# A change to a kernel

A Trainium2 kernel in Tile. Each change is traced through the code before it is run; then its result is given, and at the end why.

## The inputs

From the reference program:

~~~python
D_MODEL = 1024
BATCH = 1
SEQ = 512
DEPTH = 2
CHUNK = 64
Q_BLOCK = 128
N_A_LAYERS = DEPTH // 2
N_B_LAYERS = DEPTH - N_A_LAYERS
SSM_GROUP = 16
N_GROUPS = D_MODEL // SSM_GROUP
SSM_STATE = 64
HEAD_DIM = 64
N_HEADS = D_MODEL // HEAD_DIM
D_FF = 2816
CONV_W = 3
EPS = 1e-6
DT_MIN = 1e-3
DT_MAX = 1e-1
kernel_name = "yoco_s5_stickbreak_hybrid"
_drawn_inputs = setup_inputs
def setup_inputs(seed: int = 0) -> dict:
    key = jax.random.key(seed)
    ks = iter(jax.random.split(key, 32))
    def nrm(shape, scale):
        return scale * jax.random.normal(next(ks), shape, jnp.float32)
    def gain(shape):
        return 1.0 + nrm(shape, 0.02)
    d, f = D_MODEL, D_FF
    na, nb = N_A_LAYERS, N_B_LAYERS
    G, P, H = N_GROUPS, SSM_STATE, SSM_GROUP
    n_idx = jnp.arange(P, dtype=jnp.float32)
    x = nrm((BATCH, SEQ, d), 1.0)
    a_norm = gain((na, d))
    a_w_in = nrm((na, d, d), d ** -0.5)
    a_lam_re = -0.5 + nrm((na, G, P), 0.01)
    a_lam_im = math.pi * n_idx + nrm((na, G, P), 0.01)
    a_b_re = nrm((na, G, P, H), (2 * H) ** -0.5)
    a_b_im = nrm((na, G, P, H), (2 * H) ** -0.5)
    a_c_re = nrm((na, G, H, P), P ** -0.5)
    a_c_im = nrm((na, G, H, P), P ** -0.5)
    a_d = nrm((na, d), 1.0)
    a_log_dt = jax.random.uniform(next(ks), (na, G), jnp.float32, math.log(DT_MIN), math.log(DT_MAX))
    a_w_glu = nrm((na, d, 2 * d), d ** -0.5)
    kv_norm = gain((d,))
    w_kv = nrm((d, 2 * d), d ** -0.5)
    k_norm = gain((HEAD_DIM,))
    b_norm = gain((nb, d))
    b_w_q = nrm((nb, d, d), d ** -0.5)
    b_q_norm = gain((nb, HEAD_DIM))
    b_w_o = nrm((nb, d, d), d ** -0.5)
    ffn_norm = gain((DEPTH, d))
    ffn_w_up = nrm((DEPTH, d, 2 * f), d ** -0.5)
    ffn_conv_w = nrm((DEPTH, CONV_W, f), CONV_W ** -0.5)
    ffn_conv_b = nrm((DEPTH, f), 0.02)
    ffn_w_down = nrm((DEPTH, f, d), f ** -0.5)
    return {"x": x, "a_norm": a_norm, "a_w_in": a_w_in, "a_lam_re": a_lam_re, "a_lam_im": a_lam_im,
            "a_b_re": a_b_re, "a_b_im": a_b_im, "a_c_re": a_c_re, "a_c_im": a_c_im, "a_d": a_d,
            "a_log_dt": a_log_dt, "a_w_glu": a_w_glu, "kv_norm": kv_norm, "w_kv": w_kv, "k_norm": k_norm,
            "b_norm": b_norm, "b_w_q": b_w_q, "b_q_norm": b_q_norm, "b_w_o": b_w_o,
            "ffn_norm": ffn_norm, "ffn_w_up": ffn_w_up, "ffn_conv_w": ffn_conv_w,
            "ffn_conv_b": ffn_conv_b, "ffn_w_down": ffn_w_down}
def setup_inputs(seed=0):
    import zlib
    import numpy as np
    out = dict(_drawn_inputs(seed))
    spreads = {}
    factors = {'a_norm': 5.938,
     'a_lam_re': 8.0,
     'kv_norm': 5.124,
     'k_norm': 8.0,
     'b_norm': 8.0,
     'b_q_norm': 8.0,
     'ffn_norm': 2.875,
     'ffn_conv_b': 4.198}
    for name, (base, spread) in spreads.items():
        noise = np.random.default_rng([zlib.crc32(name.encode()), seed]).standard_normal(out[name].shape)
        drawn = base * np.exp(spread * noise) if base else spread * noise
        out[name] = __import__('jax').numpy.asarray(drawn.astype(out[name].dtype))
    for name, factor in factors.items():
        out[name] = (out[name] * factor).astype(out[name].dtype)
    return out
~~~

## The kernel

This version passes the check below. Parts that the changes do not touch are left out, as marked.

~~~python
import math
from contextlib import ExitStack
import concourse.bass as bass
import concourse.tile as tile
from concourse import mybir
from concourse.masks import make_identity
F32 = mybir.dt.float32
F32R = mybir.dt.float32r
BF16 = mybir.dt.bfloat16
AF = mybir.ActivationFunctionType
ALU = mybir.AluOpType
PSUM = bass.MemoryType.PSUM
P = 128
T = 512
D = 1024
DC = D // P
FF = 2816
FC = FF // P
NH = 16
HD = 64
EPS = 1e-6
LINE = 16
def lined(make, shape, dt, **kw):
    n = math.prod(shape[1:])
    if n % LINE == 0:
        return make(shape, dt, **kw)
    t = make([shape[0], -(-n // LINE) * LINE], dt, **kw)[:, :n]
    return t if len(shape) == 2 else t.rearrange("p (a b) -> p a b", b=shape[2])
SQ_DVE = (True, False, True)
class Env:
    def __init__(self, ctx, tc):
        self.tc = tc
        self.nc = tc.nc
        self.sb = ctx.enter_context(tc.tile_pool(name="sb", bufs=1))
        self.pp = ctx.enter_context(tc.tile_pool(name="pp", bufs=1, space=PSUM))
# ... lines 36 to 38 left out
        self.ident = self.tile([P, P], F32, "ident")
        make_identity(nc, self.ident)
        self.ones = self.tile([P, P], F32, "ones")
        nc.vector.memset(self.ones, 1.0)
        self.epst = self.tile([P, 1], F32, "epst")
        nc.vector.memset(self.epst, EPS)
        self.h = self.tile([P, DC, T], F32, "hT")
        self.hT = [self.h[:, i] for i in range(DC)]
    def tile(self, shape, dt, tag, bufs=1):
        self.n += 1
        return lined(self.sb.tile, shape, dt, name=f"t{self.n}_{tag}", tag=tag, bufs=bufs)
    def scope(self, name):
        return self.tc.tile_pool(name=name, bufs=1, reuse_waits="tile")
    def pt(self, pool, shape, dt, tag, bufs=1):
        self.n += 1
        return lined(pool.tile, shape, dt, name=f"p{self.n}_{tag}", tag=tag, bufs=bufs)
    def bank(self, i=None):
        if i is None:
            i = self.bi
            self.bi = (self.bi + 1) % 8
        self.n += 1
        return self.pp.tile([P, T], F32, name=f"b{self.n}_{i}", tag=f"b{i}", bufs=1)
class WStream:
    RAW, OUT = 3, 3
    def __init__(self, env, plan):
        self.e = env
        self.plan = plan
        self.raw = {}
        self.half = {}
        self.done = {}
        self.ld = 0
        self.sp = 0
        self.i = 0
        self.look = self.OUT - 1
    def _load(self, i):
        ap, nk, nc_, gain = self.plan[i][:4]
        t = self.e.tile([P, nk, nc_], F32, "wraw", self.RAW)
        self.e.nc.sync.dma_start(t, ap.rearrange("(k p) c -> p k c", p=P))
        self.raw[i] = t
    def ahead(self, n):
        while self.ld < n:
            self._load(self.ld)
            self.ld += 1
    def split(self, n):
        while self.sp < n:
            self.high(self.sp)
            self.low(self.sp)
    def high(self, i):
        e, nc = self.e, self.e.nc
        ap, nk, nc_, gain = self.plan[i][:4]
        t = self.raw.pop(i)
        hi = e.tile([P, nk, nc_], F32R, "whi", self.OUT)
        if gain is None:
            nc.scalar.copy(hi, t)
        else:
            for k in range(nk):
                nc.scalar.activation(hi[:, k], t[:, k], AF.Copy, scale=gain[:, k : k + 1])
        self.half[i] = t, hi
    def low(self, i):
        e, nc = self.e, self.e.nc
        ap, nk, nc_, gain = self.plan[i][:4]
        eng = nc.gpsimd if len(self.plan[i]) > 4 and self.plan[i][4] else nc.vector
        t, hi = self.half.pop(i)
        lo = e.tile([P, nk, nc_], F32R, "wlo", self.OUT)
        if gain is None:
# ... lines 104 to 111 left out
    def take(self):
        i = self.i
        self.i += 1
        n = len(self.plan)
        while self.ld < min(n, i + self.look + self.RAW - 1):
            if self.ld - self.sp >= self.RAW:
                self.split(self.sp + 1)
            self.ahead(self.ld + 1)
        self.split(min(n, i + self.look))
        return self.done.pop(i)
def split_x(e, srcs, gain, tag="x"):
    nc = e.nc
    hi = [e.tile([P, T], F32R, f"{tag}hi{i}") for i in range(len(srcs))]
    lo = [e.tile([P, T], F32R, f"{tag}lo{i}") for i in range(len(srcs))]
    for i, s in enumerate(srcs):
        split_one(e, s, hi[i], lo[i], None if gain is None else gain[:, i : i + 1])
    return hi, lo
def split_one(e, s, hi, lo, gain=None):
    nc = e.nc
    if gain is None:
        nc.scalar.copy(hi, s)
        nc.vector.tensor_tensor(out=lo, in0=s, in1=hi, op=ALU.subtract)
    else:
        nc.scalar.activation(hi, s, AF.Copy, scale=gain)
        nc.vector.scalar_tensor_tensor(out=lo, in0=s, scalar=gain, in1=hi, op0=ALU.mult, op1=ALU.subtract)
def exp_ln_tables(e):
    nc = e.nc
    e.tc.keep_in_program_order(nc.scalar.add_instruction(
        mybir.InstLoadActFuncSet(name=nc.get_next_instruction_name(), act_func_set_id=6, ins=[], outs=[])))
def rsqrt_act(e, out, ms, shape, tag):
    nc = e.nc
    y = e.tile(shape, F32, f"{tag}y")
    t = e.tile(shape, F32, f"{tag}t")
    nc.scalar.activation(y, ms, AF.Ln)
    nc.scalar.activation(y, y, AF.Exp, scale=-0.5)
    nc.vector.tensor_tensor(out=t, in0=y, in1=y, op=ALU.mult)
    nc.vector.scalar_tensor_tensor(out=t, in0=t, scalar=-0.5, in1=ms, op0=ALU.mult, op1=ALU.mult)
    nc.vector.scalar_tensor_tensor(out=out, in0=t, scalar=1.5, in1=y, op0=ALU.add, op1=ALU.mult)
def rsqrt(*args):
    for _ in rsqrt_steps(*args):
        pass
def rsqrt_steps(e, out, ms, shape, tag):
    v = e.nc.vector
    i = e.tile(shape, mybir.dt.int32, f"{tag}i")
    t = e.tile(shape, F32, f"{tag}t")
    yield v.tensor_scalar(
        out=i, in0=ms.bitcast(mybir.dt.int32), scalar1=-0.5, scalar2=1597463007.0, op0=ALU.mult, op1=ALU.add)
    y = i.bitcast(F32)
    for k in range(4):
        yield v.tensor_tensor(out=t, in0=y, in1=y, op=ALU.mult)
        yield v.scalar_tensor_tensor(out=t, in0=t, scalar=-0.5, in1=ms, op0=ALU.mult, op1=ALU.mult)
        o = out if k == 3 else y
        yield v.scalar_tensor_tensor(out=o, in0=t, scalar=1.5, in1=y, op0=ALU.add, op1=ALU.mult)
def sum_sq(e, pool, srcs, v=True):
    nc = e.nc
    acc = e.pt(pool, [P, T], F32, "ssacc")
    for i, s in enumerate(srcs):
        t = e.pt(pool, [P, T], F32, "sstmp", 2) if i else acc
        nc.scalar.activation(t, s, AF.Square)
        if i:
            (nc.vector if v else nc.gpsimd).tensor_tensor(out=acc, in0=acc, in1=t, op=ALU.add)
    return acc
def rstd_cols(e, acc, bank=None):
    nc = e.nc
    ps = e.bank(bank)
    for tb in range(4):
        nc.tensor.matmul(ps[:, tb : tb + 1], acc[:, tb * P : (tb + 1) * P], e.ones[:, 0:1], start=True, stop=True)
    ms = e.tile([P, 4], F32, "rsms")
    nc.vector.tensor_scalar(out=ms, in0=ps[:, 0:4], scalar1=1.0 / D, scalar2=EPS, op0=ALU.mult, op1=ALU.add)
    r = e.tile([P, 4], F32, "rstd4", 2)
    rsqrt(e, r, ms, [P, 4], "rs")
    return r
def rstd_rows(e, pool, r, bank=None):
    nc = e.nc
    dg = e.pt(pool, [P, 4, P], F32, "fv", 2)
    for tb in range(4):
        nc.vector.tensor_scalar(out=dg[:, tb], in0=e.ident, scalar1=r[:, tb : tb + 1], scalar2=None, op0=ALU.mult)
    ps = e.bank(bank)
    nc.tensor.matmul(ps, e.ones, dg.rearrange("p a b -> p (a b)"), start=True, stop=True)
    out = e.pt(pool, [P, T], F32, "rsrow")
    nc.scalar.copy(out, ps)
    return out
def mm3(nc, ps, whi, wlo, xhi, xlo, start, stop):
    nc.tensor.matmul(ps, whi, xhi, start=start, stop=False)
    nc.tensor.matmul(ps, whi, xlo, start=False, stop=False)
    nc.tensor.matmul(ps, wlo, xhi, start=False, stop=stop)
def fm_chunk(e, ws, ps, pieces, xhi, xlo):
    k = 0
    tot = sum(pieces)
    for nk in pieces:
        whi, wlo = ws.take()
        for j in range(nk):
            mm3(e.nc, ps, whi[:, j], wlo[:, j], xhi[k], xlo[k], k == 0, k == tot - 1)
            k += 1
# ... lines 206 to 221 left out
LAST_DOWN = ((2, 3, 6, 7), (4, 5, 0, 1))
TURN_H = (3, 6, 9, 12)
def turn_h(e, i):
    pss = [e.bank(6 + j) for j in range(2)]
    for j, ps in enumerate(pss):
        for tb in range(4):
            c = slice(tb * P, (tb + 1) * P)
            e.nc.tensor.transpose(ps[:, c], e.hT[2 * i + j][:, c], e.ident)
    for j, ps in enumerate(pss):
        e.nc.scalar.copy(e.hT[2 * i + j], ps)
def ffn(e, ws, gain, cw, cb, out=None):
    nc = e.nc
# ... lines 234 to 292 left out
def attn_plan(w_kv, w_q, gkv, gb):
    plan = []
    for g in range(4):
        for w, c0, gain in ((w_kv, 0, gkv), (w_q, 0, gb), (w_kv, D, gkv)):
            for k in (0, 4):
                plan.append((w[k * P : (k + 4) * P, c0 + g * 256 : c0 + (g + 1) * 256], 4, 256, gain[:, k : k + 4]))
    return plan
def wo_plan(w_o):
    plan = []
    for a, b in WO_PARTS[:-1]:
        n = D // (b - a)
        plan += [(w_o[a * P : b * P, c : c + n], b - a, n, None) for c in range(0, D, n)]
    return plan + [(w_o[i * P : (i + 1) * P], 1, D, None) for i in range(*WO_PARTS[-1])]
def attn_consts(e, pool):
    nc = e.nc
    c = {}
    c["identr"] = e.pt(pool, [P, P], F32R, "identr")
    nc.vector.tensor_copy(c["identr"], e.ident)
    c["edge"] = e.pt(pool, [P, T], F32, "edge")
    nc.gpsimd.memset(c["edge"], 0.0)
    nc.gpsimd.affine_select(
        out=c["edge"], in_=c["edge"], compare_op=ALU.not_equal, fill=1.0, base=T - P - 1, pattern=[[-1, T]],
        channel_multiplier=1)
    return c
MAIN_RATIO = 0.792
WO_RATIO = 0.743
TURNS = tuple((head, kind) for head in range(2) for kind in ("k", "q"))
PAIR = (
# ... lines 321 to 323 left out
LAST_BANKS = 6
DIRECT = 4
WO_PARTS = ((0, 4), (4, 6), (6, 8))
ZB = 3
WB = 7
SB = 1
RB = 2
KB = 1
class Attention:
# ... lines 333 to 351 left out
    def t(self, shape, dt, tag, bufs=1):
        self.e.n += 1
        return lined(self.pool.tile, shape, dt, name=f"a{self.e.n}_{tag}", tag=tag, bufs=bufs)
    def project(self, g):
        e, nc, ws = self.e, self.nc, self.ws
        for i, kind in enumerate(("k", "q", "v")):
# ... lines 358 to 377 left out
            else:
                raw = self.t([P, 16, HD], F32, "raw", RB)
                for b in range(2):
                    nc.scalar.copy(raw[:, 8 * b : 8 * b + 8].rearrange("p a b -> p (a b)"), pss[b])
                kh = self.t([P, 16, HD], F32, "kh", KB)
                nc.scalar.activation(kh, raw, AF.Square)
                ms = self.t([P, 4, 4], F32, "hms")
                flat = lambda t: t.rearrange("p a b -> p (a b)")
                nc.vector.tensor_reduce(out=flat(ms), in_=kh, axis=mybir.AxisListType.X, op=ALU.add)
                nc.vector.tensor_tensor(
                    out=ms, in0=ms, in1=self.r4sq.unsqueeze(2).broadcast_to([P, 4, 4]), op=ALU.mult)
                nc.vector.tensor_scalar(out=ms, in0=ms, scalar1=EPS, scalar2=None, op0=ALU.add)
                f = self.t([P, 4, 4], F32, "hf")
                rsqrt(e, flat(f), flat(ms), [P, 16], "hr")
                nc.vector.tensor_tensor(
                    out=f, in0=f, in1=self.r4.unsqueeze(2).broadcast_to([P, 4, 4]), op=ALU.mult)
                kh = self.t([P, 16, HD], F32, "kh", KB)
                nc.vector.tensor_tensor(
                    out=kh, in0=raw, in1=flat(f).unsqueeze(2).broadcast_to([P, 16, HD]), op=ALU.mult)
                if kind == "q":
                    nc.gpsimd.tensor_tensor(
                        out=kh, in0=kh, in1=self.grow.unsqueeze(1).broadcast_to([P, 16, HD]), op=ALU.mult)
                ks = self.t([P, 16, 2, HD], F32R, f"{kind}s", SB)
                nc.scalar.copy(ks[:, :, 0], kh)
                nc.vector.tensor_tensor(out=ks[:, :, 1], in0=kh, in1=ks[:, :, 0], op=ALU.subtract)
                self.st[g, kind] = ks
            yield
    def zbank(self):
        b = self.e.bank(2 + self.zb % ZB)
        self.zb += 1
        return b
    def tbank(self):
        b = self.e.bank((5, 7)[self.tb % 2])
        self.tb += 1
        return b
    def steps(self, pair):
# ... lines 414 to 417 left out
        def tr(hh, kind):
# ... lines 419 to 424 left out
            if kind == "q":
                q[hh] = self.t([P, T], F32R, "fmq", 4)
                nc.scalar.copy(q[hh], ps)
            else:
                a, b = (t[:, P:] for t in self.kpad[h])
                nc.vector.tensor_copy(a, ps)
                nc.scalar.copy(b[:HD], ps[HD:])
                nc.vector.tensor_copy(b[HD:], ps[:HD])
        def z(ps, o, hh, qb, start):
            lo = o - P if qb == 0 else o
            k0 = 0 if qb == 0 else P
            n = max((qb + 1) * P, 256)
            h = (2 * pair + hh) % 4
            for i, k in enumerate(self.kpad[h]):
                nc.tensor.matmul(
                    ps[:, lo : lo + n], q[hh][:, qb * P : (qb + 1) * P], k[:, k0 : k0 + n],
                    start=start and i == 0, stop=i == 1, skip_group_check=True)
# ... lines 442 to 464 left out
        def tstep(u):
# ... lines 466 to 475 left out
            for i in order:
                hh, qb, kb = blocks[i]
                v, o = place[hh, qb]
                o += kb * P
                m = nc.tensor.transpose(ps[:, i * P : (i + 1) * P], w[v][:, o : o + P], e.ident)
                if i != order[0]:
                    e.tc.keep_in_program_order(m)
            wt[u] = self.t([P, T], F32, "wt", 4)
            nc.scalar.copy(wt[u], ps)
        pv = []
        def pvmm(hh, kb, u, o, first=False, last=False, pin=True):
            if not pv:
                pv.append(e.bank(6))
            n = T - kb * P
            h = (2 * pair + hh) % 4
            m = nc.tensor.matmul(
                pv[0][hh * HD : (hh + 1) * HD, kb * P :], self.v[g][:, kb, h * HD : (h + 1) * HD], wt[u][:, o : o + n],
                start=first, stop=last, skip_group_check=True)
            if pin:
                e.tc.keep_in_program_order(m)
        def pstep(u):
# ... lines 497 to 504 left out
            else:
# ... lines 506 to 511 left out
                else:
                    hi, lo = (e.tile([P, T], F32R, f"x{n}{pair}") for n in ("hi", "lo"))
# ... lines 514 to 516 left out
    def schedule(self):
        S = {0: self.steps(0)}
# ... lines 519 to 534 left out
def wo_part(e, ws, o, pairs, last):
# ... lines 536 to 538 left out
    def add(d, ps):
        nc.vector.tensor_tensor(out=e.hT[d], in0=ps, in1=e.hT[d], op=ALU.add)
    if not last:
        for i in pairs:
# ... lines 543 to 545 left out
            hi[i] = e.tile([P, T], F32R, f"xhi{i}")
            lo[i] = e.tile([P, T], F32R, f"xlo{i}")
# ... lines 548 to 552 left out
                ps = e.bank(d % 2)
                col = slice((d - c) * P, (d - c + 1) * P)
                for j, i in enumerate(pairs):
                    mm3(nc, ps, whi[:, j, col], wlo[:, j, col], hi[i], lo[i], j == 0, j == len(pairs) - 1)
                    yield
                add(d, ps)
    else:
        w = {}
        for d0, d1 in ((0, LAST_BANKS), (LAST_BANKS, DC)):
            pss = [e.bank(d) for d in range(d0, d1)]
            for j, i in enumerate(pairs):
                if i not in w:
                    while i >= len(o):
                        yield
                    hi[i], lo[i] = o[i]
                    w[i] = ws.take()
                whi, wlo = w[i]
                for d, ps in zip(range(d0, d1), pss):
                    col = slice(d * P, (d + 1) * P)
                    mm3(nc, ps, whi[:, 0, col], wlo[:, 0, col], hi[i], lo[i], j == 0, j == len(pairs) - 1)
                    yield
                    if j == len(pairs) - 1:
                        add(d, ps)
def attention(e, ws, grow, r4=None):
    nc = e.nc
    with e.tc.tile_pool(name="attn", bufs=1, reuse_waits="tile") as pool:
        xhi, xlo = split_x(e, e.hT, None)
        if r4 is None:
            r4 = rstd_cols(e, sum_sq(e, pool, e.hT, False), 7)
        c = attn_consts(e, pool)
        a = Attention(e, pool, ws, c, grow, xhi, xlo, r4)
        for _ in a.project(0):
            pass
        side = a.schedule()
        n = main = 0
        for g in range(1, 4):
            for _ in a.project(g):
                main += 1
                while n < main * MAIN_RATIO:
                    next(side, None)
                    n += 1
        n = main = 0
        for lo, hi in WO_PARTS:
            last = hi == DC
            while len(a.o) < (lo + 1 if last else hi):
                next(side)
            for _ in wo_part(e, ws, a.o, range(lo, hi), last):
                main += 1
                while n < main * WO_RATIO:
                    next(side, None)
                    n += 1
G = 64
NP = 32
L = 8
C = T // L
TWO_PI = 2.0 * math.pi
INV_2PI = 1.0 / TWO_PI
MAGIC = 12582912.0
PI_A = 6.28125
PI_B = 0.0019350051879882812
PI_C = TWO_PI - PI_A - PI_B
PI_LIM = 3.1415925
GLU_PASSES = ((0, 4, 256), (4, 4, 256))
WIN_POOL = (1, 4)
ROT_POOL = 2
TAB_BUFS = 1
START_MANUAL = {mybir.EngineType.PE, mybir.EngineType.Activation, mybir.EngineType.DVE}
START = (
    "warm 4", "chain 20", "warm 6", "gains", "sq 0", "chain 1", "sq 1", "x 0", "sq 3", "high 0", "chain 9", "x 1",
    "x 2", "whi 0", "low 0", "high 1", "chain 2", "sq 2", "hT 1", "hT 0", "high 2", "x 3", "x 4", "wlo 0",
    "chain 5", "p 1", "chain 4", "low 1", "chain 1", "low 2", "chain 4", "high 3", "p 1", "x 5", "sq 7", "low 3",
    "p 3", "chain 7", "whi 1", "high 4", "high 5", "hT 2", "wlo 1", "low 4", "p 1", "hT 3", "x 6", "p 2", "x 7",
    "chain 10", "sq 5", "high 6", "sq 4", "sq 6", "high 7", "low 5", "hT 4", "bc", "p 1", "low 6", "st0", "whi 2",
    "chain 4", "p 3", "low 7", "hT 6", "hT 5", "st 1", "alt 3", "bc", "alt 3", "bc", "alt 1", "p 3",
    "alt 20", "wlo 2", "look 2", "p 1", "bc", "alt 1", "hT 7",
)
ST_BANK = 6
EXP_BANK = 7
G_BANK = 7
LAG_BANKS = ((1, 1), (6, 6), (6, 6), (6, 6))
P_BANKS = ((0, 1), (6, 0), (0, 1), (0, 1))
BC_BANKS = (4, 5, 4, 5)
X_BANKS = (2, 3, 4, 5, 6, 7, 2, 3)
GLU_POOL = (True, False)
ORDER = (
    10, "turn 0 0", 1, "weights 0 0", "weights 0 1", "rotations 0", 3, "vectors 0", "turn_weights 0 0", "lags 0 0",
    "turn_weights 0 1", 1, "turn_lags 0 0", "turn 0 1", "outs 0 1", "inject 0 0", "inject 0 1", "states 0", "lags 0 1",
    "weights 1 0", 1, "turn_lags 0 1", 3, "toeplitz 0 0", 1, "outs 0 0", 3, "toeplitz 0 1", 5, "turn 1 0", "turn 1 1",
    "output 0 0", "weights 1 1", 1, "outs 1 0", "output 0 1", "rotations 1", "turn_output 0 0", "outs 1 1",
    "turn_weights 1 0", 1, "turn_output 0 1", "turn_weights 1 1", "inject 1 0", "inject 1 1", "states 1", "lags 1 0",
    1, "vectors 1", "turn_lags 1 0", "lags 1 1", 2, "weights 2 0", "turn_lags 1 1", "toeplitz 1 0", "toeplitz 1 1", 9,
    "turn 2 0", "turn 2 1", "output 1 0", 2, "turn_weights 2 0", "output 1 1", "weights 2 1", "outs 2 0",
    "turn_output 1 0", "rotations 2", 1, "turn_output 1 1", "outs 2 1", "turn_weights 2 1", "inject 2 0", "inject 2 1",
    "states 2", "lags 2 0", 2, "vectors 2", "weights 3 0", "turn_lags 2 0", "lags 2 1", 2, "turn 3 0", "vectors 3",
    "turn_lags 2 1", "toeplitz 2 0", "toeplitz 2 1", "turn 3 1", 6, "weights 3 1", "output 2 0", 2, "turn_weights 3 0",
    "output 2 1", "outs 3 0", "rotations 3", 2, "turn_output 2 0", "turn_weights 3 1", "outs 3 1", "inject 3 0",
    "inject 3 1", "states 3", 2, "turn_output 2 1", "lags 3 0", 2, "turn_lags 3 0", "lags 3 1", 4, "turn_lags 3 1",
    "toeplitz 3 0", "toeplitz 3 1", 12, "output 3 0", 4, "turn_output 3 0", "output 3 1", 4, "turn_output 3 1",
)
def win_plan(w_in):
    return [(w_in[k * P : (k + 4) * P, q * 256 : (q + 1) * 256], 4, 256, None, (q, k) > WIN_POOL) for q in range(4) for k in (0, 4)]
def glu_plan(w_glu):
    return [
        (w_glu[k * P : (k + nk) * P, c0 + c : c0 + c + n], nk, n, None, GLU_POOL[i])
        for i, (k, nk, n) in enumerate(GLU_PASSES) for c in range(0, D, n) for c0 in (D, 0)]
def flat(t):
    n = len(t.shape) - 1
    names = "abcd"[:n]
    return t.rearrange(f"p {' '.join(names)} -> p ({' '.join(names)})")
def rev_angle(e, pool, r, ang, shape, tag):
    v = e.nc.vector
    n = e.pt(pool, shape, F32, f"{tag}n")
    yield v.tensor_scalar(out=n, in0=ang, scalar1=INV_2PI, scalar2=MAGIC, op0=ALU.mult, op1=ALU.add)
    yield v.tensor_scalar(out=n, in0=n, scalar1=-MAGIC, scalar2=None, op0=ALU.add)
    src = ang
    for c in (PI_A, PI_B, PI_C):
        yield v.scalar_tensor_tensor(out=r, in0=n, scalar=-c, in1=src, op0=ALU.mult, op1=ALU.add)
        src = r
    yield v.tensor_scalar(out=r, in0=r, scalar1=PI_LIM, scalar2=-PI_LIM, op0=ALU.min, op1=ALU.max)
def exact_exp(e, pool, out, x, shape, tag, bank=None):
    v = e.nc.vector
    if bank is None:
        c = e.pt(pool, shape, F32, f"{tag}c")
    else:
        c = e.bank(bank)[:, 0 : shape[1] * shape[2]].rearrange("p (a b) -> p a b", a=shape[1])
    n = e.pt(pool, shape, F32, f"{tag}n")
    r = e.pt(pool, shape, F32, f"{tag}r")
    i = e.pt(pool, shape, mybir.dt.int32, f"{tag}i")
    yield v.tensor_scalar(out=c, in0=x, scalar1=-87.0, scalar2=88.0, op0=ALU.max, op1=ALU.min)
    yield v.tensor_scalar(out=n, in0=c, scalar1=1.0 / math.log(2.0), scalar2=MAGIC, op0=ALU.mult, op1=ALU.add)
    yield v.tensor_scalar(out=n, in0=n, scalar1=-MAGIC, scalar2=None, op0=ALU.add)
    hi = 0.693145751953125
    yield v.scalar_tensor_tensor(out=r, in0=n, scalar=-hi, in1=c, op0=ALU.mult, op1=ALU.add)
    yield v.tensor_scalar(out=i, in0=n, scalar1=127.0, scalar2=8388608.0, op0=ALU.add, op1=ALU.mult)
    yield v.scalar_tensor_tensor(out=r, in0=n, scalar=hi - math.log(2.0), in1=r, op0=ALU.mult, op1=ALU.add)
    yield v.tensor_scalar(out=c, in0=r, scalar1=1.0 / 5040.0, scalar2=None, op0=ALU.mult)
    for k in (720.0, 120.0, 24.0, 6.0, 2.0, 1.0):
        yield v.scalar_tensor_tensor(out=c, in0=c, scalar=1.0 / k, in1=r, op0=ALU.add, op1=ALU.mult)
    yield v.scalar_tensor_tensor(out=out, in0=c, scalar=1.0, in1=i.bitcast(F32), op0=ALU.add, op1=ALU.mult)
def cmul_steps(eng, tmp, o_re, o_im, a, b):
    for o, x, y, op in ((o_re, 0, 1, ALU.subtract), (o_im, 1, 0, ALU.add)):
        t1, t2 = tmp()
        yield eng.tensor_tensor(out=t1, in0=a[0], in1=b[x], op=ALU.mult)
        yield eng.tensor_tensor(out=t2, in0=a[1], in1=b[y], op=ALU.mult)
        yield eng.tensor_tensor(out=o, in0=t1, in1=t2, op=op)
def cmul(*args):
    run(cmul_steps(*args))
def run(steps):
    for _ in steps:
        pass
def alternate(*chains):
    chains = list(chains)
    while chains:
        for c in list(chains):
            try:
                yield next(c)
            except StopIteration:
                chains.remove(c)
class S5:
    def __init__(self, e, pool, ws):
        self.e, self.nc, self.pool, self.ws = e, e.nc, pool, ws
        self.kt, self.w1, self.up, self.u, self.tab, self.pv, self.gl, self.part, self.ktt = ({} for _ in range(9))
        self.ghi, self.glo = [], []
    def t(self, shape, dt, tag, bufs=1):
        return self.e.pt(self.pool, shape, dt, tag, bufs)
    def load(self, tmp, a_norm, x, lam_re, lam_im, log_dt, b_re, b_im, c_re, c_im, a_d):
        e, nc = self.e, self.nc
        self.slab = e.pt(tmp, [P, 2048], F32, "slab")
        self.xt = [e.pt(tmp, [P, D], F32, f"xt{j}") for j in range(4)]
        nrow = self.nrow = e.pt(tmp, [2 * DC, P], F32, "nrow")
        rows = self.rows = e.pt(tmp, [P, P], F32, "rows")
        ldt = self.ldt = e.pt(tmp, [96, 2], F32, "ldt")
        dma = nc.sync.dma_start
        dma(ldt[64:96], log_dt.rearrange("(q a) -> q a", a=2))
        dma(rows[0:32], lam_re.rearrange("(q a) p -> q (a p)", a=2))
        dma(rows[32:64], lam_im.rearrange("(q a) p -> q (a p)", a=2))
        xv = x.rearrange("(m i) d -> i m d", i=4)
# ... lines 730 to 745 left out
    def consts(self, tmp):
        e, nc = self.e, self.nc
        self.eye = self.t([P, 16], F32, "eye")
        nc.vector.tensor_reduce(
            out=self.eye, in_=e.ident.rearrange("p (b h) -> p h b", h=16), axis=mybir.AxisListType.X, op=ALU.add)
        self.iota = self.t([P, 16], F32, "iota")
        ii = e.pt(tmp, [P, 16], mybir.dt.int32, "iotai")
# ... lines 753 to 755 left out
        self.swap = e.pt(tmp, [P, P], F32, "swap")
        nc.gpsimd.tensor_copy(self.swap.rearrange("p (k c) -> p k c", k=2), e.ident.rearrange("p (c k) -> p k c", k=2))
        self.hpi = self.t([P, 1], F32, "hpi")
        nc.gpsimd.memset(self.hpi, math.pi / 2)
# ... lines 760 to 763 left out
        for t in self.tz + self.cm[0] + self.cm[1]:
            nc.gpsimd.memset(t, 0.0)
        self.vl = [self.t([P, 8, P], F32, f"vl{k}") for k in range(2)]
        self.s = [[self.t([P, 8, C], F32, f"s{i}{g}") for g in range(2)] for i in range(2)]
        for t in self.s[0] + self.s[1]:
            nc.gpsimd.memset(t[:, :, 0:1], 0.0)
    def steps(self, t):
        return t.rearrange("p (i k c) -> p k i c", i=4, k=2)
    def gains(self):
        e, nc = self.e, self.nc
        ps = e.bank(6)
        nc.tensor.transpose(ps[:, 0 : 2 * DC], self.nrow, e.ident[0 : 2 * DC, 0 : 2 * DC])
        self.gain = self.t([P, 2 * DC], F32, "gain")
        nc.vector.tensor_copy(self.gain, ps[:, 0 : 2 * DC])
        self.skip = self.t([P, DC, 16], F32, "skip")
        K = [P, DC, 16]
        nc.gpsimd.tensor_tensor(
            out=self.skip, in0=self.eye.unsqueeze(1).broadcast_to(K), in1=self.gain[:, DC:].unsqueeze(2).broadcast_to(K),
            op=ALU.mult)
        self.xhi, self.xlo, self.xps = [], [], []
    def turn_x(self, d):
        ps = self.e.bank(X_BANKS[d])
        for j in range(4):
            self.nc.tensor.transpose(
                ps[:, j * P : (j + 1) * P].rearrange("p (k c) -> p c k", k=2), self.xt[j][:, d * P : (d + 1) * P],
                self.e.ident)
        self.xps.append(ps)
    def high(self, d):
        hi = self.e.tile([P, T], F32R, f"xhi{d}")
        self.nc.scalar.activation(hi, self.xps[d], AF.Copy, scale=self.gain[:, d : d + 1])
        self.xhi.append(hi)
    def low(self, d):
        lo = self.e.tile([P, T], F32R, f"xlo{d}")
        self.nc.vector.scalar_tensor_tensor(
            out=lo, in0=self.xps[d], scalar=self.gain[:, d : d + 1], in1=self.xhi[d], op0=ALU.mult, op1=ALU.subtract)
        self.xlo.append(lo)
    def residual(self, d):
        self.nc.scalar.copy(self.e.hT[d].rearrange("p (c j) -> p j c", j=L), self.steps(self.xps[d]))
    def squares(self, tmp, h, j):
        sq = self.e.pt(tmp, [P, 512], F32, "sq")
        self.nc.scalar.activation(
            sq, self.xt[j][:, 512 * h : 512 * h + 512], AF.Square, accum_out=self.ss[:, h, j : j + 1])
    def stats(self):
        e, nc = self.e, self.nc
        self.r4 = self.t([P, 4], F32, "r4")
        m = self.t([P, 4], F32, "ms")
        yield nc.vector.tensor_tensor(out=m, in0=self.ss[:, 0], in1=self.ss[:, 1], op=ALU.add)
        ps = e.bank(ST_BANK)
        nc.tensor.matmul(ps[:, 0:4], self.swap, m, start=True, stop=True)
        yield nc.vector.tensor_scalar(out=m, in0=ps[:, 0:4], scalar1=1.0 / D, scalar2=EPS, op0=ALU.mult, op1=ALU.add)
        yield from rsqrt_steps(e, self.r4, m, [P, 4], "rs")
    def params(self, tmp):
        e, nc = self.e, self.nc
        S = [P, NP]
# ... lines 818 to 823 left out
        ps = e.bank(7)
        nc.tensor.transpose(ps[:, 0:96], self.rows[0:96], e.ident[0:96, 0:96])
        lam = e.pt(tmp, [P, 3, NP], F32, "lam")
        yield nc.vector.tensor_copy(flat(lam), ps[:, 0:96])
        den = e.pt(tmp, S, F32, "den")
        sq = e.pt(tmp, N2, F32, "sqd")
# ... lines 830 to 874 left out
        def factor():
            t1, t2 = (e.pt(tmp, S, F32, n) for n in ("f1", "f2"))
            yield ts(out=am, in0=self.are_[:, 1], scalar1=-1.0, scalar2=None, op0=ALU.add)
            for o, x, y, op in ((fre, am, self.aim_[:, 1], ALU.add), (fim, self.aim_[:, 1], am, ALU.subtract)):
                yield tt(out=t1, in0=x, in1=lam[:, 0], op=ALU.mult)
                yield tt(out=t2, in0=y, in1=lam[:, 1], op=ALU.mult)
                yield tt(out=o, in0=t1, in1=t2, op=op)
                yield tt(out=o, in0=o, in1=den, op=ALU.mult)
        def powers():
            k = 1
            while k < L:
                o = slice(k + 1, 2 * k + 1)
                yield from cmul_steps(
                    nc.vector, lambda: (g1[:, 0:k], g2[:, 0:k]), self.are_[:, o], self.aim_[:, o],
                    (bc(self.are_[:, k], k), bc(self.aim_[:, k], k)), (self.are_[:, 1 : k + 1], self.aim_[:, 1 : k + 1]))
                k *= 2
        def rounding():
            yield ts(out=n16, in0=n16, scalar1=MAGIC, scalar2=-MAGIC, op0=ALU.add, op1=ALU.add)
            gp(out=a16, in0=a16, in1=n16, op=ALU.subtract)
            gp(out=a16, in0=a16, in1=l16, op=ALU.add)
        yield from alternate(powers(), factor(), rounding())
        lim_ = PI_LIM / TWO_PI
        yield ts(out=a16, in0=a16, scalar1=lim_, scalar2=-lim_, op0=ALU.min, op1=ALU.max)
        nc.scalar.activation(n16, a16, AF.Abs)
        nc.scalar.activation(self.e_s, a16, AF.Sin, scale=TWO_PI)
        nc.scalar.activation(self.e_c, n16, AF.Sin, scale=-TWO_PI, bias=self.hpi)
        gps = e.bank(G_BANK).rearrange("p (k l q) -> p k l q", k=2, l=L)
        self.gre, self.gim = gps[:, 0], gps[:, 1]
        yield from cmul_steps(
            nc.vector, lambda: (g1, g2), self.gre[:, ::-1], self.gim[:, ::-1],
            (bc(fre, L), bc(fim, L)), (self.are_[:, 0:L], self.aim_[:, 0:L]))
    def turn_bc(self):
        e, nc = self.e, self.nc
        self.b = [self.t([P, NP, 16], F32, f"b{k}") for k in range(2)]
        self.c = [self.t([P, NP, 16], F32, f"c{k}") for k in range(2)]
        for i, (t, rows) in enumerate(((self.b, slice(0, 64)), (self.c, slice(64, P)))):
            for half in range(2):
                ps = e.bank(BC_BANKS[2 * i + half])
                for h in range(8):
                    hh = 8 * half + h
                    cols = slice(hh * P, hh * P + P) if i else bass.DynSlice(hh, P, step=16)
                    nc.tensor.transpose(ps[:, h * 64 : (h + 1) * 64], self.slab[rows, cols], e.ident[rows, rows])
                v = ps.rearrange("p (h k q) -> p k q h", h=8, k=2)
                for k in range(2):
                    nc.scalar.activation(
                        t[k][:, :, 8 * half : 8 * half + 8], v[:, k], AF.Copy, scale=-1.0 if i and k else 1.0)
                yield
    def project(self, q):
        e, nc, ws = self.e, self.nc, self.ws
        pss = [e.bank(b) for b in P_BANKS[q]]
        reg = [pss[j // 2][:, (j % 2) * 256 : (j % 2) * 256 + 256] for j in range(4)]
        for piece in range(2):
            whi, wlo = ws.take()
            for jj in range(4):
                k = 4 * piece + jj
                for j in range(4):
                    xh = self.xhi[k][:, j * P : (j + 1) * P]
                    xl = self.xlo[k][:, j * P : (j + 1) * P]
                    st = k == 0 and j % 2 == 0
                    nc.tensor.matmul(reg[j], xh, whi[:, jj], start=st, stop=False, skip_group_check=True)
                    nc.tensor.matmul(reg[j], xh, wlo[:, jj], start=False, stop=False, skip_group_check=True)
                    nc.tensor.matmul(reg[j], xl, whi[:, jj], start=False, stop=k == 7, skip_group_check=True)
                    if j % 2:
                        self.reg = reg
                        yield
    def read(self, q):
        reg = self.reg
        up = self.up[q] = self.t([C, 16, L, 16], F32, "up")
        for j in (0, 4, 1, 5, 2, 6, 3, 7):
            i, k = j % 4, j // 4
            pp = slice(C * k, C * k + C)
            self.nc.scalar.activation(
                up[:, :, j], reg[i][pp].rearrange("p (g h) -> p g h", h=16), AF.Copy, scale=self.r4[pp, i : i + 1])
    def turn(self, q, half):
        e, nc = self.e, self.nc
        if half == 0:
            self.u[q] = self.t([P, 16, C], F32, f"u{q % 3}")
        ps = e.bank(2)
        for i in range(8):
            nc.tensor.transpose(ps[:, i * C : (i + 1) * C], flat(self.up[q][:, 8 * half + i]), e.ident[0:C, 0:C])
        nc.scalar.copy(flat(self.u[q][:, 8 * half : 8 * half + 8]), ps)
    def tmp(self, shape):
        return lambda: (self.t(shape, F32, "tt1", 2), self.t(shape, F32, "tt2", 2))
    def weights(self, q, half):
        W = [P, 4, L, 16]
        w1 = self.w1[q, half] = [self.t(W, F32, f"w1{k}", 3) for k in range(2)]
        sl = slice(8 * q + 4 * half, 8 * q + 4 * half + 4)
        gb = [g[:, :, sl].rearrange("p l q -> p q l").unsqueeze(3).broadcast_to(W) for g in (self.gre, self.gim)]
        bb = [b[:, sl].unsqueeze(2).broadcast_to(W) for b in self.b]
        cmul(self.nc.vector, self.tmp(W), w1[0], w1[1], gb, bb)
        for g in range(2):
            pp = slice(64 * g, 64 * g + 64)
            for k in range(2):
                self.nc.scalar.copy(self.cm[half][k][pp, :, g], self.c[k][pp, sl])
    def turn_weights(self, q, half):
        e, nc = self.e, self.nc
        for k in range(2):
            ps = e.bank(3 - k)
            for i in range(4):
                nc.tensor.transpose(ps[:, i * P : (i + 1) * P], flat(self.w1[q, half][k][:, i]), e.ident)
            nc.scalar.copy(flat(self.vl[k][:, 4 * half : 4 * half + 4]), ps)
    def rotations(self, q):
        K = [P, 8, 8, 8]
        tab = self.tab[q] = [self.t(K, F32, f"tab{k}", TAB_BUFS) for k in range(2)]
        s2 = slice(8 * q, 8 * q + 8)
        hi = [x[:, s2, 8:16].unsqueeze(3).broadcast_to(K) for x in (self.e_c, self.e_s)]
        lo = [x[:, s2, 0:8].unsqueeze(2).broadcast_to(K) for x in (self.e_c, self.e_s)]
        if q < ROT_POOL:
            cmul(self.nc.vector, self.tmp(K), tab[0], tab[1], hi, lo)
        else:
            cmul(self.nc.gpsimd, lambda: (self.t(K, F32, "tp1"), self.t(K, F32, "tp2")), tab[0], tab[1], hi, lo)
    def lags(self, q, half):
        e, nc = self.e, self.nc
        w1 = self.w1.pop((q, half))
        sl = slice(8 * q + 4 * half, 8 * q + 4 * half + 4)
        cm = self.cm[half]
        ps = e.bank(LAG_BANKS[q][half])
        for k in range(2):
            for i in range(4):
                nc.tensor.matmul(
                    ps[32 * i : 32 * i + 32, 0:P], flat(cm[k][:, i]), flat(w1[k][:, i]), start=k == 0, stop=False,
                    skip_group_check=True)
        nc.tensor.matmul(
            ps[:, P - 16 : P], e.ident, self.skip[:, 2 * q + half], start=False, stop=True, skip_group_check=True)
        ktt = self.ktt[q, half] = self.t([P, P], F32, "ktt", 2)
        nc.scalar.copy(ktt, ps[:, 0:P])
    def turn_lags(self, q, half):
        e, nc = self.e, self.nc
        ps = e.bank(LAG_BANKS[q][half])
        nc.tensor.transpose(ps[:, 0:P], self.ktt.pop((q, half)), e.ident)
        kt = self.t([P, 8, 16], F32, "kt", 4)
        nc.scalar.copy(flat(kt), ps[:, 0:P])
        self.kt[q, half] = kt
    def toeplitz(self, q, half):
        kt = self.kt.pop((q, half))
        for i in range(L):
            n = 16 * (i + 1)
            self.nc.sync.dma_start(self.tz[half][0:n, i], kt[P - n : P])
    def outs(self, q, half):
        nc = self.nc
        W = [P, 4, L, 16]
        w2d = [self.t(W, F32, f"w2d{k}") for k in range(2)]
        tp = (self.t(W, F32, "tp1"), self.t(W, F32, "tp2"))
        mul = lambda o, a, b: nc.gpsimd.tensor_tensor(out=o, in0=a, in1=b, op=ALU.mult)
        sl = slice(8 * q + 4 * half, 8 * q + 4 * half + 4)
        cr, cn = (c[:, sl].unsqueeze(2).broadcast_to(W) for c in self.c)
        ar, ai = (
            a[:, 1 : L + 1, sl].rearrange("p l q -> p q l").unsqueeze(3).broadcast_to(W) for a in (self.are_, self.aim_))
        mul(tp[0], ar, cr)
        mul(tp[1], ai, cn)
        nc.gpsimd.tensor_tensor(out=w2d[0], in0=tp[0], in1=tp[1], op=ALU.add)
        mul(tp[0], ar, cn)
        mul(tp[1], ai, cr)
        nc.gpsimd.tensor_tensor(out=w2d[1], in0=tp[0], in1=tp[1], op=ALU.subtract)
        for k in range(2):
            for g in range(2):
                nc.sync.dma_start(
                    self.w2[half][64 * k : 64 * k + 64, g].rearrange("p a b -> p (a b)"), flat(w2d[k][64 * g : 64 * g + 64]))
    def inject(self, q, half):
        e, nc = self.e, self.nc
        if half == 0:
            self.pv[q] = [e.bank(4), e.bank(5)]
        for k in range(2):
            for i in range(4 * half, 4 * half + 4):
                for g in range(2):
                    pp = slice(64 * g, 64 * g + 64)
                    nc.tensor.matmul(
                        self.pv[q][k][pp, i * C : (i + 1) * C], self.vl[k][:, i, pp], self.u[q][:, 2 * i + g], start=i == 0,
                        stop=i == 7, skip_group_check=True)
    def states(self, q):
        nc = self.nc
        K = [P, 8, C]
        dec = self.t(K, F32, "dec")
        nc.scalar.copy(dec, self.rmag[:, 8 * q : 8 * q + 8].unsqueeze(2).broadcast_to(K))
        nc.gpsimd.memset(dec[:, :, 0:1], 0.0)
        pv = [t[:, :] for t in self.pv[q]]
        cs, sn = (t.rearrange("p a b c -> p (a b c)") for t in self.tab[q])
        tt = nc.vector.tensor_tensor
        t1, t2 = self.tmp([P, T])()
        tt(out=t1, in0=pv[1], in1=sn, op=ALU.mult)
        tt(out=t2, in0=pv[0], in1=sn, op=ALU.mult)
        for k, (t, op) in enumerate(((t1, ALU.add), (t2, ALU.subtract))):
            tt(out=pv[k], in0=pv[k], in1=cs, op=ALU.mult)
            tt(out=pv[k], in0=pv[k], in1=t, op=op)
            nc.vector.tensor_tensor_scan(pv[k], flat(dec), pv[k], 0.0, ALU.mult, ALU.add)
        w = lambda t: t.rearrange("p (a b) -> p a b", a=8)[:, :, 0 : C - 1]
        t1, t2 = self.tmp([P, T])()
        tt(out=t1, in0=pv[1], in1=sn, op=ALU.mult)
        tt(out=t2, in0=pv[0], in1=sn, op=ALU.mult)
        for k, (t, op) in enumerate(((t1, ALU.subtract), (t2, ALU.add))):
            tt(out=pv[k], in0=pv[k], in1=cs, op=ALU.mult)
            for g in range(2):
                pp = slice(64 * g, 64 * g + 64)
                tt(out=self.s[q % 2][g][64 * k : 64 * k + 64, :, 1:C], in0=w(pv[k])[pp], in1=w(t)[pp], op=op)
    def output(self, q, half):
        e, nc = self.e, self.nc
        u = self.u[q]
        py = e.bank(6)
        for i in range(4):
            pr = 4 * half + i
            for g in range(2):
                o = py[64 * g : 64 * g + 64, i * P : (i + 1) * P]
                nc.tensor.matmul(o, u[:, 2 * pr + g], self.tz[half][:, :, 2 * i + g], start=i == 0, stop=False, skip_group_check=True)
            for g in range(2):
                o = py[64 * g : 64 * g + 64, i * P : (i + 1) * P]
                nc.tensor.matmul(
                    o, self.s[q % 2][g][:, pr], self.w2[half][:, g, i], start=False, stop=i == 3, skip_group_check=True)
        gl = self.gl[q, half] = self.t([C, L, 4, 2, 16], F32, "gl")
        for g in range(2):
            nc.scalar.activation(
                gl[:, :, :, g].rearrange("p i q h -> p q i h"),
                py[64 * g : 64 * g + 64].rearrange("p (q i h) -> p q i h", q=4, i=L), AF.Gelu_apprx_tanh)
    def turn_output(self, q, half):
        e, nc = self.e, self.nc
        gl = self.gl.pop((q, half))
        ps = e.bank(3)
        for i in range(L):
            nc.tensor.transpose(ps[:, i * C : (i + 1) * C], flat(gl[:, i]), e.ident[0:C, 0:C])
        d = 2 * q + half
        hi, lo = self.own[d] if q == 0 else [e.tile([P, T], F32R, f"x{n}{d}") for n in ("hi", "lo")]
        split_one(e, ps, hi, lo)
        self.ghi.append(hi)
        self.glo.append(lo)
    def first_pass(self):
        e, nc, ws = self.e, self.nc, self.ws
        k0, nk, n = GLU_PASSES[0]
        for c in range(0, DC, n // P):
            for k in (1, 0):
                whi, wlo = ws.take()
                for d in range(c, c + n // P):
                    ps = e.bank(d % 2)
                    o = (d - c) * P
                    for j in range(nk):
                        while j >= len(self.ghi):
                            yield
                        mm3(nc, ps, whi[:, j, o : o + P], wlo[:, j, o : o + P], self.ghi[j], self.glo[j], j == 0, j == nk - 1)
                        if j < nk - 1:
                            yield
                    if k:
                        self.part[d] = self.store(d)
                    nc.scalar.copy(self.part[d][k], ps)
                    yield
    def store(self, d):
        if d < 2:
            if d == 0:
                self.p0 = self.t([P, 4, T], F32, "up")
            return [self.p0[:, 2 * d], self.p0[:, 2 * d + 1]]
        if d < 4:
            t = self.t([P, 2, T], F32, f"u{d - 1}")
            return [t[:, 0], t[:, 1]]
        if d < 6:
            v = flat(self.vl[d - 4]).rearrange("p (k t) -> p k t", k=2)
            return [v[:, 0], v[:, 1]]
        return [self.t([P, T], F32, f"w1{k}", 3) for k in range(2)]
    def second_pass(self):
        e, nc, ws = self.e, self.nc, self.ws
# ... lines 1131 to 1149 left out
    def filler(self):
        for q in range(1, 4):
            yield from self.project(q)
            self.read(q)
        yield from self.first_pass()
# ... lines 1155 to 1172 left out
    def warm(self, n):
        ps = self.e.bank(0)
        for _ in range(n):
            self.nc.tensor.matmul(ps[:, 0:P], self.e.ident, self.e.ident, start=True, stop=True)
    def run(self, vectors):
        fill = self.filler()
        self.own = [[self.t([P, T], F32R, f"g{n}{d}") for n in ("hi", "lo")] for d in range(2)]
        self.tmp([P, T])()
        self.read(0)
        for step in ORDER:
# ... lines 1183 to 1185 left out
            else:
                name, *at = step.split()
                if name != "vectors":
                    getattr(self, name)(*map(int, at))
                elif vectors:
                    vectors(self.pool, *map(int, at))
        for _ in fill:
            pass
def s5(e, ws, a_norm, x, lam_re, lam_im, log_dt, b_re, b_im, c_re, c_im, a_d, vectors=None):
    with e.scope("s5") as pool:
        s = S5(e, pool, ws)
        E = mybir.EngineType
        with e.scope("s5a") as tmp:
            with e.tc.manual_schedule(engines=START_MANUAL):
                chain = s.start(tmp, a_norm, x, lam_re, lam_im, log_dt, b_re, b_im, c_re, c_im, a_d)
            run(chain)
        with e.tc.manual_schedule(engines={E.PE}):
            with e.scope("s5b") as s.pool:
                s.run(vectors)
                s.second_pass()
_INS = [
# ... lines 1207 to 1210 left out
_OUTS = [((1, T, D), "float32")]
class Vectors:
    def __init__(self, e, a):
        self.e, self.a = e, a
        self.va, self.vb, self.vc = (e.tile([P, n], F32, t) for t, n in (("va", 32), ("vb", 110), ("vc", 66)))
        self.gr = [e.tile([P, HD], F32, f"grow{i}") for i in range(2)]
        self.cw = [self.vb[:, 44:110].rearrange("p (k f) -> p k f", k=3), self.vc.rearrange("p (k f) -> p k f", k=3)]
        self.cb = [self.vb[:, 0:22], self.vb[:, 22:44]]
    def load(self, pool, i):
        e, a, nc = self.e, self.a, self.e.nc
        if i > 0:
            t, r, n = self.rows
            ps = e.bank(3)
            nc.tensor.transpose(ps[:, 0:n], r[0:n], e.ident[0:n, 0:n])
            nc.vector.tensor_copy(t, ps[:, 0:n])
        if i < 3:
# ... lines 1227 to 1260 left out
def kernel(**inputs):
# ... lines 1262 to 1266 left out
    for name in _INS:
        v = _np.ascontiguousarray(inputs[name])
        arrays[f"in_{name}_dram"] = v
        args[name] = nc.dram_tensor(f"in_{name}_dram", v.shape, mybir.dt.from_np(v.dtype), kind="ExternalInput").ap()
    outs = []
    for i, (shape, dtype) in enumerate(_OUTS):
        dt = mybir.dt.from_np(_np.dtype(dtype))
        outs.append(nc.dram_tensor(f"out_{i}_dram", shape, dt, kind="ExternalOutput").ap())
    with tile.TileContext(nc, schedule_with_timeline_sim=True) as tc:
        trunk(tc, args, outs[0])
    r = _run(nc, [arrays], core_ids=[0])
    return r.results[0]["out_0_dram"]
~~~

## The check

Each version is built for the chip and then run in the instruction-level simulator with its race detector on. The run must end, and the outputs must be finite and agree with the reference within bounds. A version can fail by a data race, a semaphore race, a deadlock, NaN or inf, wrong values, a read of memory that it has not written, or a refusal by the build. The simulator fills memory that was never written with NaN and refuses most reads of bytes that still belong to an earlier tile. Tile gives a tile its slot at its first write; tiles of one tag take their slots in the order in which the code first writes them, while other ready work may be reordered; a deadlock over slots is found when the kernel is built.

## Change 1, to the kernel above

~~~diff
--- before.py
+++ after.py
@@ -635,19 +635,22 @@
 X_BANKS = (2, 3, 4, 5, 6, 7, 2, 3)
 GLU_POOL = (True, False)
 ORDER = (
-    10, "turn 0 0", 1, "weights 0 0", "weights 0 1", "rotations 0", 3, "vectors 0", "turn_weights 0 0", "lags 0 0",
-    "turn_weights 0 1", 1, "turn_lags 0 0", "turn 0 1", "outs 0 1", "inject 0 0", "inject 0 1", "states 0", "lags 0 1",
-    "weights 1 0", 1, "turn_lags 0 1", 3, "toeplitz 0 0", 1, "outs 0 0", 3, "toeplitz 0 1", 5, "turn 1 0", "turn 1 1",
-    "output 0 0", "weights 1 1", 1, "outs 1 0", "output 0 1", "rotations 1", "turn_output 0 0", "outs 1 1",
-    "turn_weights 1 0", 1, "turn_output 0 1", "turn_weights 1 1", "inject 1 0", "inject 1 1", "states 1", "lags 1 0",
-    1, "vectors 1", "turn_lags 1 0", "lags 1 1", 2, "weights 2 0", "turn_lags 1 1", "toeplitz 1 0", "toeplitz 1 1", 9,
-    "turn 2 0", "turn 2 1", "output 1 0", 2, "turn_weights 2 0", "output 1 1", "weights 2 1", "outs 2 0",
-    "turn_output 1 0", "rotations 2", 1, "turn_output 1 1", "outs 2 1", "turn_weights 2 1", "inject 2 0", "inject 2 1",
-    "states 2", "lags 2 0", 2, "vectors 2", "weights 3 0", "turn_lags 2 0", "lags 2 1", 2, "turn 3 0", "vectors 3",
-    "turn_lags 2 1", "toeplitz 2 0", "toeplitz 2 1", "turn 3 1", 6, "weights 3 1", "output 2 0", 2, "turn_weights 3 0",
-    "output 2 1", "outs 3 0", "rotations 3", 2, "turn_output 2 0", "turn_weights 3 1", "outs 3 1", "inject 3 0",
-    "inject 3 1", "states 3", 2, "turn_output 2 1", "lags 3 0", 2, "turn_lags 3 0", "lags 3 1", 4, "turn_lags 3 1",
-    "toeplitz 3 0", "toeplitz 3 1", 12, "output 3 0", 4, "turn_output 3 0", "output 3 1", 4, "turn_output 3 1",
+    10, "turn 0 0", 1, "weights 0 0", "weights 0 1", "rotations 0", 3, "vectors 0", "turn_weights 0 0 0", "lags 0 0",
+    "turn_weights 0 0 1", 1, "turn_weights 0 1 0", "turn_lags 0 0", 1, "turn_weights 0 1 1", "outs 0 1", "inject 0 0",
+    "turn 0 1", 1, "inject 0 1", "states 0", "lags 0 1", "weights 1 0", 1, "turn_lags 0 1", 2, "toeplitz 0 0", 1,
+    "outs 0 0", 3, "toeplitz 0 1", 4, "turn 1 0", 1, "turn 1 1",
+    "output 0 0", "weights 1 1", 1, "turn_weights 1 0 0", "outs 1 0", 1, "turn_weights 1 0 1", "output 0 1",
+    "rotations 1", "turn_output 0 0", "turn_weights 1 1 0", "outs 1 1", 1, "turn_weights 1 1 1", "inject 1 0",
+    "inject 1 1", "states 1", "turn_output 0 1", "lags 1 0", 1, "vectors 1", "turn_lags 1 0", "lags 1 1", 1,
+    "weights 2 0", "turn_lags 1 1", "toeplitz 1 0", "toeplitz 1 1", 4, "turn 2 0", 1, "turn 2 1",
+    "output 1 0", "weights 2 1", 1, "turn_weights 2 0 0", "outs 2 0", 1, "turn_weights 2 0 1", "output 1 1",
+    "rotations 2", "turn_output 1 0", "turn_weights 2 1 0", "outs 2 1", 1, "turn_weights 2 1 1", "inject 2 0",
+    "inject 2 1", "states 2", "turn_output 1 1", "lags 2 0", 2, "vectors 2", "turn_lags 2 0", "lags 2 1", 5,
+    "weights 3 0", "turn_lags 2 1", "toeplitz 2 0", "toeplitz 2 1", "turn 3 0", 1, "turn 3 1", "vectors 3",
+    "output 2 0", "weights 3 1", 1, "turn_weights 3 0 0", "outs 3 0", 1, "turn_weights 3 0 1", "output 2 1",
+    "rotations 3", "turn_output 2 0", "turn_weights 3 1 0", "outs 3 1", 1, "turn_weights 3 1 1", "inject 3 0",
+    "inject 3 1", "states 3", "turn_output 2 1", "lags 3 0", 2, "turn_lags 3 0", "lags 3 1", 3, "turn_lags 3 1",
+    "toeplitz 3 0", "toeplitz 3 1", 8, "output 3 0", 3, "turn_output 3 0", "output 3 1", 3, "turn_output 3 1",
 )
 def win_plan(w_in):
     return [(w_in[k * P : (k + 4) * P, q * 256 : (q + 1) * 256], 4, 256, None, (q, k) > WIN_POOL) for q in range(4) for k in (0, 4)]
@@ -966,13 +969,12 @@
             pp = slice(64 * g, 64 * g + 64)
             for k in range(2):
                 self.nc.scalar.copy(self.cm[half][k][pp, :, g], self.c[k][pp, sl])
-    def turn_weights(self, q, half):
+    def turn_weights(self, q, half, k):
         e, nc = self.e, self.nc
-        for k in range(2):
-            ps = e.bank(3 - k)
-            for i in range(4):
-                nc.tensor.transpose(ps[:, i * P : (i + 1) * P], flat(self.w1[q, half][k][:, i]), e.ident)
-            nc.scalar.copy(flat(self.vl[k][:, 4 * half : 4 * half + 4]), ps)
+        ps = e.bank(2)
+        for i in range(4):
+            nc.tensor.transpose(ps[:, i * P : (i + 1) * P], flat(self.w1[q, half][k][:, i]), e.ident)
+        nc.scalar.copy(flat(self.vl[k][:, 4 * half : 4 * half + 4]), ps)
     def rotations(self, q):
         K = [P, 8, 8, 8]
         tab = self.tab[q] = [self.t(K, F32, f"tab{k}", TAB_BUFS) for k in range(2)]
@@ -985,7 +987,7 @@
             cmul(self.nc.gpsimd, lambda: (self.t(K, F32, "tp1"), self.t(K, F32, "tp2")), tab[0], tab[1], hi, lo)
     def lags(self, q, half):
         e, nc = self.e, self.nc
-        w1 = self.w1.pop((q, half))
+        w1 = self.w1[q, half]
         sl = slice(8 * q + 4 * half, 8 * q + 4 * half + 4)
         cm = self.cm[half]
         ps = e.bank(LAG_BANKS[q][half])
@@ -1044,7 +1046,7 @@
     def states(self, q):
         nc = self.nc
         K = [P, 8, C]
-        dec = self.t(K, F32, "dec")
+        dec = self.t(K, F32, "dec", 2)
         nc.scalar.copy(dec, self.rmag[:, 8 * q : 8 * q + 8].unsqueeze(2).broadcast_to(K))
         nc.gpsimd.memset(dec[:, :, 0:1], 0.0)
         pv = [t[:, :] for t in self.pv[q]]
~~~

### Trace

1. The hunks, in the diff's order.
 - `ORDER` is rewritten: different filler counts between steps, `turn_weights` split per `k`, and other places for `turn`, `inject`, `lags`, `turn_lags`, `toeplitz` and `output`. Among others it touches banks 0 to 6 and tags `up`, `u*`, `w1*`, `kt`, `ktt`, `gl`.
 - `turn_weights(q, half, k)` does one `k` per call, on `e.bank(2)`, where `e.bank(3 - k)` used banks 3 and 2.
 - `lags` reads `self.w1[q, half]` in place of popping it.
 - `dec` gets 2 buffers of `[P, 8, C]` F32, which is 8·64·4 = 2048 bytes more per partition.

2. `turn_weights`. Every `ORDER` entry carries three numbers, matching the new signature, and all sixteen (q, half, k) triples occur. For each, `flat(self.w1[q, half][k][:, i])` is [128,128], four transposes fill 512 columns, one bank of 2 KiB, and `nc.scalar.copy` evacuates it. Bank 2 is shared with `turn`, whose `ps = e.bank(2)` is also filled and copied within one call. Each bank-2 tile's accessors are therefore all issued before the next bank-2 tile is first written. Sharing costs time only.

3. `lags` without the pop. Is `w1` still in the dictionary when the moved `turn_weights` needs it? `"lags 0 0"` now stands before `"turn_weights 0 0 1"`, and with the pop gone the key is there. Slots: `w1{k}` has 3 buffers, so the fourth, `weights 1 1`, takes over from `weights 0 0`; the last reader of that one, `turn_weights 0 0 1`, is far earlier. This holds in the same way for later ones: `weights 2 0` follows `turn_weights 0 1 1` and `lags 0 1`.

4. `dec` with two buffers. The copy writes all of it, the `memset` rewrites column 0 of each group, and the scan reads `flat(dec)`. Rotation gives each `states` call its own tile, fully written. The growth is 2 KiB and the pool total cannot be formed from the printed lines.

5. Filler counts. The body for integer entries in `run` is left out; the integers can only advance `fill = self.filler()`, which is otherwise drained after `ORDER`. In `project`, a yield follows `if j % 2`, so each `jj` gives 2 yields, each piece 8, each project 16. The `p` entries in `START` are 1+1+3+1+2+1+3+3+1 = 16, which is project 0, and `filler` starts at q = 1. So advances 1 to 16 are project 1, advance 17 runs `read(1)` and opens project 2, advance 33 runs `read(2)`, and advance 49 runs `read(3)` and opens `first_pass`.

6. `up` has one buffer: is each `turn` issued before the next `read`? Running totals of the new list: 10 `turn 0 0`; 11 `weights`, `rotations 0`; 14 `turn_weights 0 0 0`, `lags 0 0`, `turn_weights 0 0 1`; 15 `turn_weights 0 1 0`, `turn_lags 0 0`; 16 `turn_weights 0 1 1`, `outs 0 1`, `inject 0 0`, `turn 0 1`; 17 `inject 0 1`, `states 0`, `lags 0 1`, `weights 1 0`; 18 `turn_lags 0 1`; 20 `toeplitz 0 0`. `turn 0 1` at 16 precedes `read(1)` at 17. `turn 1 1` falls at 29, before 33; `turn 2 1` at 39, before 49.

7. `inject 0 0` now precedes `turn 0 1`. It reads `self.u[q][:, 2 * i + g]` for i = 0..3, indices 0 to 7, which `turn 0 0` wrote, and `vl[k][:, 0..3]`, which `turn_weights 0 0 0` and `0 0 1` wrote. `inject 0 1` comes after `turn 0 1` and both `turn_weights 0 1` calls. No unwritten bytes are read.

8. Bank 1 around totals 17 and 18. `LAG_BANKS` gives (1, 1) for q = 0, and `P_BANKS[2]` is (0, 1). Who holds bank 1 when `turn_lags 0 1` first writes it?
 - Advance 17: `read(1)`, then project 2 calls `e.bank(0)` and `e.bank(1)`. For `jj = 0`, j = 0 and 1 write `pss[0]`, which is bank 0, and it yields. Bank 1 has no write yet.
 - `lags 0 1`: its own bank-1 tile is written by matmuls and read by `nc.scalar.copy(ktt, ps[:, 0:P])`.
 - Advance 18: j = 2 and 3 write `reg[2]` and `reg[3]`, in `pss[1]`. That is the first write of project 2's bank-1 tile, which takes the one slot of tag `b1` when the `lags` tile is released.
 - `turn_lags 0 1`: `ps = e.bank(LAG_BANKS[q][half])` is bank 1 again, and the transpose into `ps[:, 0:P]` is its first write. It needs the slot that project 2 now holds.

9. When does project 2 release bank 1? Its tile's accessors include the matmuls of advances 20, 22, ... 32 and the activations of `read(2)` at advance 33. All those matmuls are issued after `turn_lags 0 1`. The code runs inside `manual_schedule(engines={E.PE})`, so TensorE's order is the written one, and the TensorE page of the Trainium skill says MATMULs start and complete in program order. The transpose waits for the release; the release waits for matmuls behind the transpose. That is a cycle.

10. Can another order undo it? Tiles of one tag are first written in code order, so `turn_lags 0 1` cannot take `b1` before advance 18's tile. `bufs=1` in `bank` leaves no second slot. In the earlier list the totals were 15 at `lags 0 1` and 16 at `turn_lags 0 1`, both before project 2 opened at 17; the new counts move them to 17 and 18. If slots instead followed the `tile()` calls, `lags 0 1` would already be blocked behind project 2.

11. The other banks, briefly. Project 1 holds bank 6 until 17; `output 0 0` comes at 29 and `lags 1 0` at 32. Lags for q ≥ 1 use bank 6, as does `output`; each fills and evacuates within its call. `turn_output` and `vectors` have bank 3.

12. `first_pass` stores. It opens at 49 after four `turn_output` calls, so j = 0..3 have `ghi`. The first store, `p0` on tag `up`, falls at 52, after `turn 3 1` at 50. `part[2]` on `u1` falls at 68, after the listed filler ends at 3+8+3+3 past 55, which is 72; `output 1 1`, the last user of `u[1]`, was issued at about 41. Parts 4 to 7, in `vl` and `w1`, come at 81 and later, after `inject 3 1`. These close.

13. Weighing: the bank-1 cycle of steps 8 and 9 depends on no timing, only on the written PE order and a one-slot tag. It is met when slots are assigned, before any value is computed. The remaining uncertainty is the unseen integer branch of `run` and the unformed space total with 2 KiB added. The forecast is a deadlock over the bank-1 slot at `turn_lags 0 1`, found while building.

Verdict before the run: it deadlocks (chance of passing: 4 in 100).

### Result

The version deadlocked.

~~~text
DeadlockException: Deadlock detected!
Tile p266_vrow_1337 (needed by I-1338, InstDMACopy from kernel.py::1238) is waiting for a slot of tag 'vrow' of pool 's5b' (bufs=1); all of that tag's slots are held by p173_vrow_760.
Tile t263_whi_1324 (needed by I-1325, InstTensorCopy from kernel.py::92) is waiting for a slot of tag 'whi' of pool 'sb' (bufs=3); all of that tag's slots are held by t151_whi_665, t193_whi_872, t215_whi_1027.
Tile t295_wraw_1512 (needed by I-1513, InstDMACopy from kernel.py::76) is waiting for a slot of tag 'wraw' of pool 'sb' (bufs=3); all of that tag's slots are held by t192_wraw_870, t214_wraw_1025, t262_wraw_1322.
Tile b208_1_955 (needed by I-956, InstMatmult from kernel.py::1006) is waiting for a slot of tag 'b1' of pool 'pp' (bufs=1); all of that tag's slots are held by b191_1_869.
Tile p293_tp1_1500 (needed by I-1502, InstTensorTensor from kernel.py::1020) is waiting for a slot of tag 'tp1' of pool 's5b' (bufs=1); all of that tag's slots are held by p246_tp1_1207.
Tile p294_tp2_1501 (needed by I-1503, InstTensorTensor from kernel.py::1020) is waiting for a slot of tag 'tp2' of pool 's5b' (bufs=1); all of that tag's slots are held by p247_tp2_1208.
Tile p244_w2d0_1205 (needed by I-1211, InstTensorTensor from kernel.py::1027) is waiting for a slot of tag 'w2d0' of pool 's5b' (bufs=1); all of that tag's slots are held by p229_w2d0_1130.
Tile p386_dec_2011 (needed by I-2012, InstTensorCopy from kernel.py::1050) is waiting for a slot of tag 'dec' of pool 's5b' (bufs=2); all of that tag's slots are held by p251_dec_1265, p318_dec_1641.
If the tiles on a line above must be live at the same time, raise bufs= for their tag or give some of them another tag.
  line 1277, in kernel: with tile.TileContext(nc, schedule_with_timeline_sim=True) as tc:
~~~

## Trying a fix

Steps 8 and 9 found this: b208_1_955, needed by I-956 at kernel.py::1006, is the transpose tile of `turn_lags 0 1`, and b191_1_869, which holds tag `b1`, is project 2's. That call needs a bank which no open projection holds.

~~~diff
--- before.py
+++ after.py
@@ -630,5 +630,5 @@
 EXP_BANK = 7
 G_BANK = 7
-LAG_BANKS = ((1, 1), (6, 6), (6, 6), (6, 6))
+LAG_BANKS = ((1, 6), (6, 6), (6, 6), (6, 6))
 P_BANKS = ((0, 1), (6, 0), (0, 1), (0, 1))
 BC_BANKS = (4, 5, 4, 5)
~~~

Project 1 gives bank 6 back through `read(1)` at advance 17, before `lags 0 1`; project 2 uses banks 0 and 1, and `output 0 0` first wants bank 6 at 29. So both lag tiles are filled and copied out undisturbed. The other one-slot tags `gl`, `up`, `tab0` and `w2d0` have their last PE readers ahead of whatever waits on them. The 2048 extra bytes of `dec` and the left-out lines remain the main risk. Chance of passing: 85 in 100.

The patched version passed the check.

The run confirms that `turn_lags 0 1` on bank 6 cures the deadlock, and that the left-out lines and space fit; the patched version was not run on a chip. It keeps the whole change. By the same count, moving `"turn_lags 0 1"` before advance 18 would also avoid the cycle; that was not run. The forecast's "last PE readers" is false for `tab0`, read by VectorE, and `w2d0`, read by DMA.

## Why change 1 failed

The deciding rule is that each `bank` tag has one slot, held until the last accessor of its tile, while TensorE keeps the written order. It comes from `bufs=1` in `bank`, from `manual_schedule(engines={E.PE})` and from the build's message. Before the change, the old `ORDER` had `"lags 0 1"` at 15 and `"turn_lags 0 1"` at 16, both before project 2 opened.

On a chip. The build stops while the instructions are being ordered, so no program exists and nothing reaches a chip.

The trace in hindsight. Steps 8 and 9 decided it, and they hold. Step 12 is false in one clause: `part[2]` at 68 falls before the listed filler ends at 72, not after it. Its conclusion stands, because `output 1 1`, the last user of `u[1]`, was issued at 41.

Recounted: the `p` entries sum to 16, the listed totals end at 72, and the old list gives 15 and 16. Step 5 rested on the left-out integer branch of `run` and on unseen `start`; the reported holder fits its reading. The patched version's pass also settles the space doubt of step 13, since it keeps two `dec` buffers, and supports the conclusions of steps 11 and 12 on the other banks and stores.

To carry over. When filler counts or the places of steps in a hand-ordered TensorE stream change, recount at which advance each filler generator first writes a one-slot PSUM tag, and check that no step placed between that first write and the filler's last use of the tile first writes another tile of the same tag.
